# A change to a kernel

A Trainium2 kernel in raw Bass. Each change is traced through the code before it is run; then its result is given, and at the end why.

## The inputs

From the reference program:

~~~python
D_MODEL = 2048
BATCH = 1
SEQ = 128
DEPTH = 1
DEC_BATCH = 1
DEC_SEQ = 256
PAST_LEN = 128
GRID_W = 64
N_HEADS = 16
N_KV_HEADS = 4
HEAD_DIM = D_MODEL // N_HEADS
Q_WIDTH = N_HEADS * HEAD_DIM
KV_WIDTH = N_KV_HEADS * HEAD_DIM
HY_WIDTH = D_MODEL // 2
HY_SHORT_K = 3
HY_EMB_DIM = 33
HY_FILTER_HIDDEN = 64
HY_FAST_DECAY = 0.3
HY_SLOW_DECAY = 1.5
HY_DECAY_TARGET = 1e-2
N_BRANCH = 2
IN_WIDTH = Q_WIDTH + 2 * KV_WIDTH + 3 * HY_WIDTH + N_BRANCH * D_MODEL
N_EXPERTS = 16
EXPERT_FF = D_MODEL // 2
CAPACITY_FACTOR = 2
Q_BLOCK = 128
ROPE_THETA = 10000.0
NORM_EPS = 1e-6
kernel_name = 'hybrid_diffusion_attn_hyena_ec_step'
~~~

The reference program's inputs, by name, type and shape:

~~~text
x_prompt: float32 [1, 128, 2048]
x_sample: float32 [1, 256, 2048]
cache_k_ctx: float32 [1, 1, 128, 4, 128]
cache_v_ctx: float32 [1, 1, 128, 4, 128]
c: float32 [1, 2048]
c_ctx: float32 [2048]
w_ada: float32 [1, 2048, 12288]
b_ada: float32 [1, 12288]
g_pre_mix: float32 [1, 2048]
g_post_mix: float32 [1, 2048]
g_pre_ffn: float32 [1, 2048]
g_post_ffn: float32 [1, 2048]
w_in: float32 [1, 2048, 10240]
q_norm_g: float32 [1, 128]
k_norm_g: float32 [1, 128]
w_attn_o: float32 [1, 2048, 2048]
hy_conv_w: float32 [1, 3, 3072]
hy_conv_b: float32 [1, 3072]
hy_f1_w: float32 [1, 33, 64]
hy_f1_b: float32 [1, 64]
hy_sin_freq: float32 [1, 64]
hy_f2_w: float32 [1, 64, 64]
hy_f2_b: float32 [1, 64]
hy_f3_w: float32 [1, 64, 2048]
hy_skip: float32 [1, 1024]
w_hy_o: float32 [1, 1024, 2048]
w_out: float32 [1, 2048, 2048]
w_router: float32 [1, 2048, 16]
w_exp_gate: float32 [1, 16, 2048, 1024]
w_exp_up: float32 [1, 16, 2048, 1024]
w_exp_down: float32 [1, 16, 1024, 2048]
~~~

## The kernel

This version passes the check below. Parts that the changes do not touch are left out, as marked.

~~~python
from contextlib import ExitStack
import math
import numpy as np
import concourse.bass as bass
from concourse import mybir
F32 = mybir.dt.float32
ALU = mybir.AluOpType
ACT = mybir.ActivationFunctionType
AX_X = mybir.AxisListType.X
ds = bass.ds
P = 128
D = 2048
KT = D // P
NC_ = 512
HK = 8
TC, TL = 128, 256
T = TC + TL
MT = T // P
SEG = ((0, TC), (TC, T))
NH, NKV, HD = 16, 4, 128
GRP = NH // NKV
KVW = NKV * HD
HYW = D // 2
HYT = HYW // P
PAST = 128
NE = 16
FF = D // 2
CAPC, CAPL = 2 * TC // NE, 2 * TL // NE
SLOTS = CAPC + CAPL
EPS = 1e-6
SCALE = HD ** -0.5
HF = 64
HE = 33
MAGIC = 1.5 * 2.0 ** 23
TWO_PI = 2.0 * math.pi
PI_A = 6.28125
PI_B = float(np.float32(np.round((TWO_PI - PI_A) * 2 ** 20) / 2 ** 20))
PI_C = float(np.float32(TWO_PI - PI_A - PI_B))
PI_IN = 3.1415925
ADA_A = 8
SHIFT1, SCALE1, GATE1, SHIFT2, SCALE2, GATE2 = range(6)
C_COND, C_BADA, C_GPRE1, C_GPOST1, C_GPRE2, C_GPOST2, C_CW, C_CB, C_SKIP = 0, 32, 128, 144, 160, 176, 192, 264, 288
N_COLS = 296
T_ID, T_SEL2, T_SEL16, T_SLOT = 0, 128, 130, 146
N_TABS = 178
def build(nc, x_prompt, x_sample, cache_k, cache_v, cols, w_ada, w_in, qk_g, w_attn_o, f1_w, f_vec, f2_w,
# ... lines 47 to 49 left out
    with ctx:
        def sb(name, n):
            return ctx.enter_context(nc.sbuf_tensor(name, [P, n], F32))
        def sem(name):
            return ctx.enter_context(nc.semaphore(name))
        def view(t, off, *dims):
            n = int(np.prod(dims))
            v = t[:, off:off + n]
            if len(dims) == 1:
                return v
            names = "abcd"[:len(dims)]
            return v.rearrange(f"p ({' '.join(names)}) -> p {' '.join(names)}",
                               **{k: d for k, d in zip(names[1:], dims[1:])})
        ring_t = sb("ring", 4 * HK * NC_)
        RA, RB, RC = sb("RA", MT * D), sb("RB", MT * D), sb("RC", MT * D)
        RE, RF, RG = sb("RE", 2 * MT * D), sb("RF", 3072), sb("RG", 2048)
        KC = sb("KC", N_COLS + N_TABS)
        MODS = sb("MODS", 192 + 64 + 64)
        SM = sb("SM", 136)
        ring = view(ring_t, 0, 4, HK, NC_)
        col = KC[:, 0:N_COLS]
        ident = KC[:, N_COLS + T_ID:N_COLS + T_ID + P]
# ... lines 72 to 82 left out
        q_st = view(RA, 0, MT, GRP, HD)
        k_st = view(RA, 1536, 4, HD)
        v_st = view(RA, 2048, 4, HD)
        qT = view(RA, 2560, GRP, T)
        kT = view(RA, 4096, NC_)
        res = view(RA, 0, MT, D)
        hT = view(RB, 0, KT, T)
        scat = view(RB, 0, NE, T)
        xn = view(RC, 0, MT, D)
        Z = view(RC, 0, 3, 2, NC_)
# ... lines 93 to 95 left out
        oT = view(RC, 0, NH, T)
        mix = view(RC, 0, MT, D)
        facc = view(RC, 0, MT, D)
# ... lines 99 to 107 left out
        qkN = view(RE, 0, MT, D + KVW)
        vN = view(RE, 7680, 4, KVW)
        kcN = view(RE, 9728, KVW)
        prob = view(RE, 10240, 2, 2 * 384 + TC)
        sg = view(RE, 0, 2 * KT, T)
        xeT = view(RE, 0, KT, NE, SLOTS)
# ... lines 114 to 117 left out
        x_cur = view(RF, 0, KT, SLOTS)
        s_cur = view(RF, 768, T)
        hTe = view(RF, 1152, HK, SLOTS)
# ... lines 121 to 124 left out
        probT = view(RG, 1024, 896)
# ... lines 126 to 131 left out
        act_s, h_s = view(RG, 0, NC_), view(RG, 512, NC_)
        ye = view(RG, 1024, 2, NC_)
# ... lines 134 to 137 left out
        mx = view(SM, 36, 2, 3)
        nb = view(SM, 42, 2, 3)
        rs = view(SM, 48, 2, 3)
        ri = view(SM, 54, 2, 3)
# ... lines 142 to 145 left out
        PS = ctx.enter_context(nc.psum_tensor("PS", [P, 8, 512], F32))
        def bank(b, n=512, off=0, p0=0, p1=P):
            return PS[p0:p1, b, off:off + n]
        landed = [sem(f"landed{j}") for j in range(4)]
        blocks_used = sem("blocks_used")
        small_in, x_in, filt_in, dft_in, qk_in, cache_in, xres_in, wr_in = (
            sem(n) for n in ("small_in", "x_in", "filt_in", "dft_in", "qk_in", "cache_in", "xres_in", "wr_in"))
# ... lines 153 to 161 left out
        qkv_raw, q_ms, q_rstd, qk_done, v_done, rope_done = (
            sem(n) for n in ("qkv_raw", "q_ms", "q_rstd", "qk_done", "v_done", "rope_done"))
        staged, at_trq, at_qT, at_kT, at_s, at_max, at_exp, at_norm, at_trp, at_pa, at_pb, at_o, at_oc = (
            sem(n) for n in ("staged", "at_trq", "at_qT", "at_kT", "at_s", "at_max", "at_exp", "at_norm",
# ... lines 166 to 177 left out
        facc_zero, xe_st, sc_st, e_silu, e_h, e_htr, e_hT, e_yc, e_sc, e_acc = (
            sem(n) for n in ("facc_zero", "xe_st", "sc_st", "e_silu", "e_h", "e_htr", "e_hT", "e_yc", "e_sc",
                             "e_acc"))
        sumsq4, ms4, rstd4, diag2_ready, g2_bc, g2_used, y_ready = (
            sem(n) for n in ("sumsq4", "ms4", "rstd4", "diag2_ready", "g2_bc", "g2_used", "y_ready"))
        B_HY = ADA_A // 2
        B_QKV = B_HY + 6
        B_GA = B_QKV + 6
        B_GB = B_GA + 4
        B_AO = B_GB + 2
        B_HO = B_AO + 2
        B_WO = B_HO + 1
        B_EX = B_WO + 2
        def block(w, h, c):
            return w[h * HK * P:(h + 1) * HK * P, ds(c * NC_, NC_)].rearrange("(k p) n -> p k n", p=P)
        blk = ctx.enter_context(nc.Block())
        @blk.sync
        def _(sp):
            def turn(b, parts):
                for j, (w, h, c) in enumerate(parts):
                    if b is not None:
                        sp.wait_ge(blocks_used, b * 4 + (j - 3))
                    sp.dma_start(ring[:, j], block(w, h, c)).then_inc(landed[j], 16)
            turn(None, [(w_ada, 0, 0), (w_ada, 1, 0), (w_ada, 0, 1), (w_ada, 1, 1)])
            with sp.Fori(1, ADA_A // 2) as i:
                turn(i, [(w_ada, 0, 2 * i), (w_ada, 1, 2 * i), (w_ada, 0, 2 * i + 1), (w_ada, 1, 2 * i + 1)])
            for base, ada0, in0, n in ((B_HY, 8, 6, 6), (B_QKV, 14, 0, 6), (B_GA, 20, 12, 4)):
                with sp.Fori(0, n) as i:
                    turn(i + base, [(w_ada, 0, i + ada0), (w_ada, 1, i + ada0),
                                    (w_in, 0, i + in0), (w_in, 1, i + in0)])
            for base, w, c0 in ((B_GB, w_in, 16), (B_AO, w_attn_o, 0)):
                with sp.Fori(0, 2) as i:
                    turn(i + base, [(w, 0, 2 * i + c0), (w, 1, 2 * i + c0),
                                    (w, 0, 2 * i + (c0 + 1)), (w, 1, 2 * i + (c0 + 1))])
            turn(B_HO, [(w_hy_o, 0, c) for c in range(4)])
            with sp.Fori(0, 2) as i:
                turn(i + B_WO, [(w_out, 0, 2 * i), (w_out, 1, 2 * i),
                                (w_out, 0, 2 * i + 1), (w_out, 1, 2 * i + 1)])
            with sp.Fori(0, NE) as e:
                def rows(w, n_rows, h, c):
                    return w[ds(e * n_rows + h * HK * P, HK * P), c * NC_:(c + 1) * NC_] \
                        .rearrange("(k p) n -> p k n", p=P)
                for n in range(2):
                    for j, (w, h) in enumerate(((w_gate, 0), (w_up, 0), (w_gate, 1), (w_up, 1))):
                        sp.wait_ge(blocks_used, e * 12 + (4 * (B_EX + n) + j - 3))
                        sp.dma_start(ring[:, j], rows(w, D, h, n)).then_inc(landed[j], 16)
                for j in range(4):
                    sp.wait_ge(blocks_used, e * 12 + (4 * (B_EX + 2) + j - 3))
                    sp.dma_start(ring[:, j], rows(w_down, FF, 0, j)).then_inc(landed[j], 16)
            for m in range(MT):
                sp.wait_ge(y_ready, m + 1)
                dst = y_prompt if m == 0 else y_sample[(m - 1) * P:m * P, :]
                sp.dma_start(dst, res[:, m, :]).then_inc(out_done, 16)
            sp.wait_ge(out_done, 16 * (MT + 2))
        @blk.tensor
        def _(pe):
            mm, trp = nc.tensor.matmul, nc.tensor.transpose
            def ada(b, j0, rows_bank):
                for h in range(2):
                    pe.wait_ge(landed[j0 + h], b * 16 + 16)
                    for k in range(HK):
                        kk, g = h * HK + k, k % 4
                        last = mm(bank(rows_bank, p0=32 * g, p1=32 * g + 32), condS[:, kk, :],
                                  ring[:, j0 + h, k, :], start=kk < 4, stop=kk >= KT - 4)
                    last.then_inc(blocks_used, 1)
            def ada_cols(c, which):
                pe.wait_ge(rows_copied, c + 1)
                src = rowbuf if which == 0 else tmp
                for j in range(4):
                    last = mm(PS[:, 6, ds(c * 8 + 2 * j, 2)], src[:, j * P:(j + 1) * P], sel2,
                              start=True, stop=True)
                last.then_inc(cols_done, 1)
            def channels(b, j0, b0, rhs):
                for h in range(2):
                    pe.wait_ge(landed[j0 + h], b * 16 + 16)
                    for k in range(HK):
                        for c in range(4):
                            last = mm(bank(b0 + c, T), ring[:, j0 + h, k, c * P:(c + 1) * P],
                                      rhs[:, h * HK + k, :], start=(h == 0 and k == 0),
                                      stop=(h == 1 and k == HK - 1))
                    last.then_inc(blocks_used, 1)
            def tokens(b, j0, b0, lhs):
                for h in range(2):
                    pe.wait_ge(landed[j0 + h], b * 16 + 16)
                    for k in range(HK):
                        for m in range(MT):
                            last = mm(bank(b0 + m), lhs[:, h * HK + k, m * P:(m + 1) * P],
                                      ring[:, j0 + h, k, :], start=(h == 0 and k == 0),
                                      stop=(h == 1 and k == HK - 1))
                    last.then_inc(blocks_used, 1)
# ... lines 268 to 362 left out
            def scores(g, j):
                b0 = 2 * (j % 2)
                mm(bank(b0, 384), qT[:, j, TC:TC + P], kT[:, TC:], start=True, stop=True)
                mm(bank(b0, TC, 384), qT[:, j, 0:TC], kT[:, 0:TC], start=True, stop=True)
                mm(bank(b0 + 1, 384), qT[:, j, TC + P:T], kT[:, TC:], start=True, stop=True).then_inc(at_s, 1)
            with pe.Fori(0, NKV) as g:
                pe.wait_ge(staged, g + 1)
                for j in range(GRP):
                    for m in range(MT):
                        last = trp(bank(j, P, m * P), q_st[:, m, j, :], ident)
                    last.then_inc(at_trq, 1)
                for m in range(4):
                    last = trp(bank(4, P, m * P), k_st[:, m, :], ident)
                last.then_inc(at_trq, 1)
                pe.wait_ge(at_qT, g * 4 + 4)
                pe.wait_ge(at_kT, g + 1)
                scores(g, 0)
                for j in range(GRP):
                    if j + 1 < GRP:
                        if j >= 1:
                            pe.wait_ge(at_exp, g * 4 + j)
                        scores(g, j + 1)
                    pe.wait_ge(at_norm, g * 4 + (j + 1))
                    for kt in range(3):
                        for qt in range(2):
                            o = kt * 256 + qt * P
                            last = trp(bank(4 + o // 512, P, o % 512),
                                       prob[:, j % 2, qt * 384 + kt * P:qt * 384 + (kt + 1) * P], ident)
                    last = trp(bank(5, P, 256), prob[:, j % 2, 768:896], ident)
                    last.then_inc(at_trp, 1)
                    pe.wait_ge(at_pa, g * 4 + (j + 1))
                    pe.wait_ge(at_pb, g * 4 + (j + 1))
                    b = 6 + j % 2
                    if j >= 2:
                        pe.wait_ge(at_oc, g * 4 + (j - 1))
                    mm(bank(b, TC), v_st[:, 0, :], probT[:, 768:896], start=True, stop=True)
                    for kt in range(3):
                        last = mm(bank(b, TL, TC), v_st[:, 1 + kt, :], probT[:, kt * 256:(kt + 1) * 256],
                                  start=kt == 0, stop=kt == 2)
                    last.then_inc(at_o, 1)
                pe.wait_ge(at_oc, g * 4 + 4)
# ... lines 404 to 409 left out
            with pe.Fori(0, 2) as i:
                for a in range(2):
                    pe.wait_ge(gate_sig, i * 8 + (17 if a == 0 else 13))
                    channels(i + B_GB, 2 * a, 4 * a, hT)
            pe.wait_ge(gate_sig, 33)
# ... lines 415 to 433 left out
            def broadcast_gates(ready, done, used):
                for n in range(8):
                    pe.wait_ge(ready, n + 1)
                    if n >= 2:
                        pe.wait_ge(used, n - 1)
                    mm(bank(6 + n % 2), ones, diag[:, n % 2, :], start=True, stop=True).then_inc(done, 1)
# ... lines 440 to 489 left out
            pe.wait_ge(gat_ca, KT)
            pe.wait_ge(facc_zero, 1)
            with pe.Fori(0, NE) as e:
                pe.wait_ge(xe_st, e + 1)
                for n in range(2):
                    for h in range(2):
                        pe.wait_ge(landed[2 * h], e * 48 + 16 * (B_EX + n + 1))
                        pe.wait_ge(landed[2 * h + 1], e * 48 + 16 * (B_EX + n + 1))
                        for k in range(HK):
                            for u in range(2):
# ... lines 500 to 502 left out
                                if k == HK - 1:
                                    last.then_inc(blocks_used, 1)
                for n in range(2):
                    pe.wait_ge(e_h, e * 2 + (n + 1))
                    for j in range(4):
                        o, src, i_ = bank(3, SLOTS, (4 * n + j) * SLOTS), h_s[0:SLOTS, j * P:(j + 1) * P], \
                            ident[0:SLOTS, 0:SLOTS]
                        last = mm(o, src, i_, start=True, stop=True) if j == 0 else trp(o, src, i_)
                    last.then_inc(e_htr, 1)
                pe.wait_ge(e_hT, e + 1)
                for i in range(2):
                    pe.wait_ge(landed[2 * i], e * 48 + 16 * (B_EX + 3))
                    pe.wait_ge(landed[2 * i + 1], e * 48 + 16 * (B_EX + 3))
                    for k in range(HK):
                        for u in range(2):
                            last = mm(bank(2 + i, p0=64 * u, p1=64 * u + SLOTS), hTe[:, k, :],
                                      ring[:, 2 * i + u, k, :], start=k == 0, stop=k == HK - 1)
                            if k == HK - 1:
                                last.then_inc(blocks_used, 1)
                pe.wait_ge(sc_st, e + 1)
                for i in range(2):
                    pe.wait_ge(e_yc, e * 2 + (i + 1))
                    for m in range(MT):
                        for u in range(2):
                            n = (i * MT + m) * 2 + u
                            if n >= 4:
                                pe.wait_ge(e_acc, e * 12 + (n - 3))
                            mm(bank(4 + n % 4), s_cur[64 * u:64 * u + SLOTS, m * P:(m + 1) * P],
                               ye[64 * u:64 * u + SLOTS, i, :], start=True, stop=True).then_inc(e_sc, 1)
                pe.wait_ge(e_acc, e * 12 + 12)
            broadcast_gates(diag2_ready, g2_bc, g2_used)
        @blk.scalar
        def _(act):
            A = nc.scalar.activation
# ... lines 537 to 561 left out
            def rows(used, src_bank, dst):
                act.wait_ge(blocks_used, used)
                A(dst, bank(src_bank), ACT.Copy).then_inc(rows_copied, 1)
# ... lines 565 to 602 left out
            rows(4 * B_QKV + 22, 7, rowbuf)
            act.wait_ge(blocks_used, 4 * B_QKV + 24)
            for m in range(MT):
                A(vN[:, m, :], bank(m), ACT.Copy).then_inc(v_done, 1)
            act.wait_ge(v_done, MT)
            act.dma_start(state_v, vN[:, 0, :]).then_inc(out_done, 16)
            act.wait_ge(qk_done, 5)
            act.dma_start(state_k, qkN[:, 0, D:D + KVW]).then_inc(out_done, 16)
            with act.Fori(0, NKV) as g:
                for j in range(GRP):
                    act.wait_ge(at_trq, g * 5 + (j + 1))
                    A(qT[:, j, :], bank(j, T), ACT.Copy).then_inc(at_qT, 1)
                for j in range(GRP):
                    p = j % 2
                    act.wait_ge(at_max, g * 4 + (j + 1))
                    if j >= 2:
                        act.wait_ge(at_trp, g * 4 + (j - 1))
                    A(prob[:, p, 0:384], bank(2 * p, 384), ACT.Exp, bias=nb[:, p, 0:1], scale=SCALE,
                      accum_out=rs[:, p, 0:1])
                    A(prob[:, p, 384:768], bank(2 * p + 1, 384), ACT.Exp, bias=nb[:, p, 1:2], scale=SCALE,
                      accum_out=rs[:, p, 1:2])
                    A(prob[:, p, 768:896], bank(2 * p, TC, 384), ACT.Exp, bias=nb[:, p, 2:3], scale=SCALE,
                      accum_out=rs[:, p, 2:3])
                    act.drain()
                    act.nop().then_inc(at_exp, 1)
                    act.wait_ge(at_trp, g * 4 + (j + 1))
                    if j >= 1:
                        act.wait_ge(at_o, g * 4 + j)
                    A(probT[:, 0:512], bank(4), ACT.Copy).then_inc(at_pa, 1)
                    act.wait_ge(at_o, g * 4 + (j + 1))
                    A(oT[:, ds(g * 4 + j, 1), :], bank(6 + p, T), ACT.Copy).then_inc(at_oc, 1)
            act.wait_ge(at_oc, NH)
            act.dma_start(res[:, 0, :], x_prompt).then_inc(xres_in, 16)
            act.dma_start(res[:, 1:3, :], x_sample.rearrange("(m p) d -> p m d", p=P)).then_inc(xres_in, 16)
            act.wait_ge(out_done, 32)
            act.nop().then_inc(gate_sig, 1)
            with act.Fori(0, 4) as i:
                act.wait_ge(cols_done, i + 20)
                rows(i * 4 + (4 * B_GA + 2), 7, rowbuf)
                act.wait_ge(blocks_used, i * 4 + (4 * B_GA + 4))
                for j in range(4):
                    A(sg[:, ds(i * 4 + j, 1), :], bank(j, T), ACT.Sigmoid).then_inc(gate_sig, 1)
# ... lines 645 to 686 left out
            with act.Fori(0, NE) as e:
                for n in range(2):
                    act.wait_ge(blocks_used, e * 12 + (4 * (B_EX + n) + 4))
                    if n:
                        act.wait_ge(e_h, e * 2 + 1)
                    A(act_s[0:SLOTS, :], bank(n, p1=SLOTS), ACT.Silu).then_inc(e_silu, 1)
                for i in range(2):
                    act.wait_ge(blocks_used, e * 12 + (4 * (B_EX + 2) + 2 * i + 2))
                    for u in range(2):
                        last = A(ye[64 * u:64 * u + SLOTS, i, :], bank(2 + i, p0=64 * u, p1=64 * u + SLOTS),
                                 ACT.Copy)
                    last.then_inc(e_yc, 1)
            for m in range(MT):
                act.wait_ge(e_acc, 12 * NE)
                A(sq_scr, facc[:, m, :], ACT.Square, accum_out=ss[:, m:m + 1]).then_inc(sumsq4, 1)
                act.drain()
        @blk.gpsimd
        def _(pool):
            g_ = nc.gpsimd
            g_.memset(condS[:, :, :], 0.0).then_inc(cond_ready, 1)
            g_.memset(neghalf, -0.5)
            pool.drain()
            def inv_root(src_sem, n, cols_, done):
                pool.wait_ge(src_sem, n)
                g_.tensor_tensor(rstd[:, 0:cols_], ss[:, 0:cols_], neghalf[:, 0:cols_],
                                 ALU.pow).then_inc(done, 1)
            inv_root(ms1, 1, MT, rstd1)
            with pool.Fori(0, 5) as i:
                pool.wait_ge(q_ms, i + 1)
                g_.tensor_tensor(rstd, ss, neghalf, ALU.pow).then_inc(q_rstd, 1)
            pool.wait_ge(qk_done, 5)
            pool.wait_ge(v_done, MT)
            pool.wait_ge(cache_in, 32)
            with pool.Fori(0, NKV) as g:
                g_.tensor_copy(q_st[:, :, :, :].rearrange("p m j d -> p m (j d)"), qkN[:, :, ds(g * 512, 512)])
                g_.tensor_copy(k_st[:, 0:3, :], qkN[:, :, ds(g * HD + D, HD)])
                g_.tensor_copy(k_st[:, 3, :], kcN[:, ds(g * HD, HD)])
                g_.tensor_copy(v_st[:, :, :], vN[:, :, ds(g * HD, HD)])
                pool.drain()
                g_.memset(SM[:, 120:121], 0.0).then_inc(staged, 1)
                pool.wait_ge(at_o, g * 4 + 4)
            inv_root(ms2, 1, MT, rstd2)
            pool.wait_ge(mod3_read, 1)
            g_.memset(wr[:, :, :], 0.0)
            g_.memset(ones, 1.0).then_inc(wr_zero, 1)
            pool.wait_ge(wr_zero, 1)
            pool.dma_start(wr[:, :, 0:NE], w_router.rearrange("(k p) e -> p k e", p=P)).then_inc(wr_in, 16)
            inv_root(ms3, 1, MT, rstd3s)
            pool.wait_ge(gat_lv, KT)
            pool.wait_ge(gat_ca, KT)
            g_.memset(facc[:, :, :], 0.0).then_inc(facc_zero, 1)
            pool.wait_ge(sg_cp, 12)
            with pool.Fori(0, NE) as e:
                g_.tensor_copy(x_cur[:, :, :], xeT[:, :, ds(e, 1), :].rearrange("p k o s -> p k (o s)"))\
                    .then_inc(xe_st, 1)
                g_.tensor_copy(s_cur, scat[:, ds(e, 1), :].rearrange("p o t -> p (o t)")).then_inc(sc_st, 1)
                pool.wait_ge(e_sc, e * 12 + 12)
            g_.memset(ones, 1.0).then_inc(wr_zero, 1)
            inv_root(ms4, 1, MT, rstd4)
        @blk.vector
        def _(dve):
            V = nc.vector
            ts_, tt, stt = V.tensor_scalar, V.tensor_tensor, V.scalar_tensor_tensor
            def mean_square(sem_in, n_in, cols_, width, done):
                dve.wait_ge(sem_in, n_in)
                ts_(ss[:, 0:cols_], ss[:, 0:cols_], 1.0 / width, EPS, ALU.mult, ALU.add).then_inc(done, 1)
# ... lines 753 to 790 left out
            def read_mods(lo, hi, n):
                dve.wait_ge(cols_done, n)
                tt(mod[:, lo:hi, :], PS[:, 6, 2 * lo:2 * hi].rearrange("p (a c) -> p a c", c=2),
                   col[:, C_BADA + lo:C_BADA + hi].unsqueeze(2).to_broadcast([P, hi - lo, 2]), ALU.add)
                dve.drain()
            def gains(dst, part, gain, add):
                stt(out=dst, in0=mod[:, part * KT:(part + 1) * KT, :], scalar=add,
                    in1=col[:, gain:gain + KT].unsqueeze(2).to_broadcast([P, KT, 2]), op0=ALU.add, op1=ALU.mult)
# ... lines 799 to 900 left out
            dve.drain()
            V.memset(SM[:, 121:122], 0.0).then_inc(mod2_read, 1)
            with dve.Fori(0, NKV) as g:
                dve.wait_ge(at_trq, g * 5 + 5)
                V.tensor_copy(kT, bank(4)).then_inc(at_kT, 1)
                def maxima(j):
                    p = j % 2
                    dve.wait_ge(at_s, g * 4 + (j + 1))
                    V.reduce_max(mx[:, p, 0:1], bank(2 * p, 384), AX_X)
                    V.reduce_max(mx[:, p, 1:2], bank(2 * p + 1, 384), AX_X)
                    V.reduce_max(mx[:, p, 2:3], bank(2 * p, TC, 384), AX_X)
                    dve.drain()
                    ts_(nb[:, p, :], mx[:, p, :], -SCALE, None, ALU.mult).then_inc(at_max, 1)
                    dve.drain()
                maxima(0)
                for j in range(GRP):
                    p = j % 2
                    if j + 1 < GRP:
                        maxima(j + 1)
                    dve.wait_ge(at_exp, g * 4 + (j + 1))
                    V.reciprocal(ri[:, p, :], rs[:, p, :])
                    dve.drain()
                    for t, (lo, hi) in enumerate(((0, 384), (384, 768), (768, 896))):
                        last = ts_(prob[:, p, lo:hi], prob[:, p, lo:hi], ri[:, p, t:t + 1], None, ALU.mult)
                    last.then_inc(at_norm, 1)
                    dve.wait_ge(at_trp, g * 4 + (j + 1))
                    if j >= 1:
                        dve.wait_ge(at_o, g * 4 + j)
                    V.tensor_copy(probT[:, 512:896], bank(5, 384)).then_inc(at_pb, 1)
                dve.drain()
            read_mods(80, 96, 24)
            gains(gout[:, 1], GATE2, C_GPOST2, 0.0)
            dve.drain()
            V.memset(SM[:, 121:122], 0.0).then_inc(mod3_read, 1)
            dve.wait_ge(gate_sig, 33)
            V.memset(SM[:, 122:123], 0.0).then_inc(ao_done, 1)
            with dve.Fori(0, 2) as i:
                for a in range(2):
# ... lines 939 to 969 left out
            def diagonals(which, n, ready):
                c, q = n // 4, n % 4
                for j in range(4):
                    last = ts_(diag[:, n % 2, j * P:(j + 1) * P], ident,
                               gout[:, which, 4 * q + j, c:c + 1], None, ALU.mult)
                last.then_inc(ready, 1)
# ... lines 976 to 992 left out
            def over_experts(v):
                return v.unsqueeze(2).to_broadcast([P, MT, NE])
# ... lines 995 to 1030 left out
            def gated(m):
                s, o, n = (selC[:, :, :], CAPL, CAPC) if m == 0 else (selL[:, m - 1, :, :], 0, CAPL)
                for u in range(2):
                    last = tt(selG[:, :, 64 * u + o:64 * u + o + n], s,
                              aff[:, m, :].unsqueeze(2).to_broadcast([P, NE, n]), ALU.mult)
                last.then_inc(sg_ready, 1)
# ... lines 1037 to 1041 left out
            for m in (1, 2):
# ... lines 1043 to 1047 left out
                gated(m)
            dve.wait_ge(facc_zero, 1)
            dve.wait_ge(sg_cp, 12)
            with dve.Fori(0, NE) as e:
                for n in range(2):
                    dve.wait_ge(e_silu, e * 2 + (n + 1))
                    if n:
                        dve.wait_ge(e_htr, e * 2 + 1)
                    tt(h_s[0:SLOTS, :], act_s[0:SLOTS, :], bank(n, p0=64, p1=64 + SLOTS),
                       ALU.mult).then_inc(e_h, 1)
                dve.wait_ge(e_htr, e * 2 + 2)
                V.tensor_copy(hTe[:, :, :], bank(3, HK * SLOTS).rearrange("p (k s) -> p k s", k=HK))\
                    .then_inc(e_hT, 1)
                for i in range(2):
                    for m in range(MT):
                        for u in range(2):
                            n = (i * MT + m) * 2 + u
                            q = slice((2 * i + u) * NC_, (2 * i + u + 1) * NC_)
                            dve.wait_ge(e_sc, e * 12 + (n + 1))
                            tt(facc[:, m, q], facc[:, m, q], bank(4 + n % 4), ALU.add).then_inc(e_acc, 1)
                dve.drain()
# ... lines 1069 to 1080 left out
    def dft(L):
        ang = np.pi * (2 * np.arange(L)[None, :] + 1) * np.arange(L)[:, None] / (2 * L)
        return np.cos(ang), np.sin(ang)
# ... lines 1084 to 1091 left out
    def positions(L):
        t = np.linspace(0.0, 1.0, L, dtype=f32)
        bands = (HE - 1) // 2
        w = (f32(TWO_PI) * np.arange(L, dtype=f32) / f32(L)).astype(f32)
        f = np.linspace(1e-4, bands - 1, bands, dtype=f32)
        ang = (w[:, None] * f[None, :]).astype(f32)
        z = np.concatenate([t[:, None], np.cos(ang), -np.sin(ang)], axis=-1).astype(f32)
        lo, hi = math.log(1e-2) / 1.5, math.log(1e-2) / 0.3
        deltas = np.abs(np.linspace(lo, hi, HYW, dtype=f32))
        return z, np.exp(-t[:, None] * deltas[None, :]).astype(f32)
# ... lines 1102 to 1115 left out
def kernel(**inputs):
# ... lines 1117 to 1119 left out
    def columns(v):
        return np.asarray(v).reshape(-1, P).T
# ... lines 1122 to 1141 left out
    for name, v in ins:
        arrays[f"in_{name}"] = np.ascontiguousarray(v)
        args.append(nc.dram_tensor(f"in_{name}", v.shape, F32, kind="ExternalInput").ap())
    for name, shape in outs:
        args.append(nc.dram_tensor(f"out_{name}", shape, F32, kind="ExternalOutput").ap())
# ... lines 1147 to 1151 left out
~~~

## The check

Each version is built for the chip and then run in the instruction-level simulator with its race detector on. The run must end, and the outputs must be finite and agree with the reference within bounds. A version can fail by a data race, a semaphore race, a deadlock, NaN or inf, wrong values, a read of memory that it has not written, or a refusal by the build. The simulator fills memory that was never written with NaN and refuses most reads of bytes that still belong to an earlier tile.

## Change 1, to the kernel above

~~~diff
--- before.py
+++ after.py
@@ -80,11 +80,10 @@
         rot = view(RA, 512, 2, 2, 2, HD)
         gain_b = view(RA, 1536, 2, HD)
         t_a, t_b = view(RA, 1792, NC_), view(RA, 2304, NC_)
-        q_st = view(RA, 0, MT, GRP, HD)
-        k_st = view(RA, 1536, 4, HD)
-        v_st = view(RA, 2048, 4, HD)
-        qT = view(RA, 2560, GRP, T)
-        kT = view(RA, 4096, NC_)
+        kT = view(RA, 0, NKV, T + PAST)
+        q_st = view(RA, 2048, 2, MT, HD)
+        qT = view(RA, 2816, 2, T)
+        v_st = view(RA, 3584, 4, HD)
         res = view(RA, 0, MT, D)
         hT = view(RB, 0, KT, T)
         scat = view(RB, 0, NE, T)
@@ -129,7 +128,7 @@
         lgr = view(RG, 512, T)
         selC = view(RG, 512, NE, CAPC)
         aT, wk, cum = view(RG, 896, T), view(RG, 1280, T), view(RG, 1664, T)
-        act_s, h_s = view(RG, 0, NC_), view(RG, 512, NC_)
+        act_s, h_s = view(RF, 1536, NC_), view(RG, 0, 2, NC_)
         ye = view(RG, 1024, 2, NC_)
         ss = view(SM, 0, 12)
         neghalf = view(SM, 124, 12)
@@ -161,8 +160,8 @@
             sem(n) for n in ("u_ready", "u_tr", "u_cp", "u_dft", "z_ready", "z_inv", "yh_done"))
         qkv_raw, q_ms, q_rstd, qk_done, v_done, rope_done = (
             sem(n) for n in ("qkv_raw", "q_ms", "q_rstd", "qk_done", "v_done", "rope_done"))
-        staged, at_trq, at_qT, at_kT, at_s, at_max, at_exp, at_norm, at_trp, at_pa, at_pb, at_o, at_oc = (
-            sem(n) for n in ("staged", "at_trq", "at_qT", "at_kT", "at_s", "at_max", "at_exp", "at_norm",
+        q_staged, v_staged, at_trk, at_kT, at_trq, at_qT, at_s, at_max, at_exp, at_norm, at_trp, at_pa, at_pb, at_o, at_oc = (
+            sem(n) for n in ("q_staged", "v_staged", "at_trk", "at_kT", "at_trq", "at_qT", "at_s", "at_max", "at_exp", "at_norm",
                              "at_trp", "at_pa", "at_pb", "at_o", "at_oc"))
         mod2_read, gate_sig, ao_done, ho_done, mod3_read = (
             sem(n) for n in ("mod2_read", "gate_sig", "ao_done", "ho_done", "mod3_read"))
@@ -360,47 +359,58 @@
                 tokens(i + B_QKV, 2, 0, hT)
                 ada_cols(i + 14, 0)
             pe.wait_ge(mod2_read, 1)
-            def scores(g, j):
-                b0 = 2 * (j % 2)
-                mm(bank(b0, 384), qT[:, j, TC:TC + P], kT[:, TC:], start=True, stop=True)
-                mm(bank(b0, TC, 384), qT[:, j, 0:TC], kT[:, 0:TC], start=True, stop=True)
-                mm(bank(b0 + 1, 384), qT[:, j, TC + P:T], kT[:, TC:], start=True, stop=True).then_inc(at_s, 1)
-            with pe.Fori(0, NKV) as g:
-                pe.wait_ge(staged, g + 1)
+            pe.wait_ge(cache_in, 32)
+            for g in range(NKV):
+                for m in range(4):
+                    src = kcN[:, g * HD:(g + 1) * HD] if m == 3 else qkN[:, m, D + g * HD:D + (g + 1) * HD]
+                    last = trp(bank(g, P, m * P), src, ident)
+                last.then_inc(at_trk, 1)
+            def queries(h, j):
+                pe.wait_ge(q_staged, h + 1)
+                for m in range(MT):
+                    last = trp(bank(6, P, m * P), q_st[:, j % 2, m, :], ident)
+                last.then_inc(at_trq, 1)
+            def scores(h, g, j):
+                b0, p = 2 * (j % 2), j % 2
+                keys = kT[:, ds(g, 1), :].rearrange("p o t -> p (o t)")
+                pe.wait_ge(at_qT, h + 1)
+                mm(bank(b0, 384), qT[:, p, TC:TC + P], keys[:, TC:], start=True, stop=True)
+                mm(bank(b0, TC, 384), qT[:, p, 0:TC], keys[:, 0:TC], start=True, stop=True)
+                mm(bank(b0 + 1, 384), qT[:, p, TC + P:T], keys[:, TC:], start=True, stop=True).then_inc(at_s, 1)
+            def step(g, j, more):
+                h = g * 4 + j
+                pe.wait_ge(at_norm, h + 1)
+                for kt in range(3):
+                    for qt in range(2):
+                        o = kt * 256 + qt * P
+                        trp(bank(4 + o // 512, P, o % 512),
+                            prob[:, j % 2, qt * 384 + kt * P:qt * 384 + (kt + 1) * P], ident)
+                trp(bank(5, P, 256), prob[:, j % 2, 768:896], ident).then_inc(at_trp, 1)
+                if more or j + 2 < GRP:
+                    scores(h + 2, g + (j + 2) // GRP, j)
+                if j == 0:
+                    pe.wait_ge(v_staged, g + 1)
+                pe.wait_ge(at_pa, h + 1)
+                pe.wait_ge(at_pb, h + 1)
+                mm(bank(7, TC), v_st[:, 0, :], probT[:, 768:896], start=True, stop=True)
+                for kt in range(3):
+                    last = mm(bank(7, TL, TC), v_st[:, 1 + kt, :], probT[:, kt * 256:(kt + 1) * 256],
+                              start=kt == 0, stop=kt == 2)
+                last.then_inc(at_o, 1)
+                if more or j + 3 < GRP:
+                    queries(h + 3, j + 3)
+            queries(0, 0)
+            pe.wait_ge(at_kT, NKV)
+            scores(0, 0, 0)
+            queries(1, 1)
+            scores(1, 0, 1)
+            queries(2, 2)
+            with pe.Fori(0, NKV - 1) as g:
                 for j in range(GRP):
-                    for m in range(MT):
-                        last = trp(bank(j, P, m * P), q_st[:, m, j, :], ident)
-                    last.then_inc(at_trq, 1)
-                for m in range(4):
-                    last = trp(bank(4, P, m * P), k_st[:, m, :], ident)
-                last.then_inc(at_trq, 1)
-                pe.wait_ge(at_qT, g * 4 + 4)
-                pe.wait_ge(at_kT, g + 1)
-                scores(g, 0)
-                for j in range(GRP):
-                    if j + 1 < GRP:
-                        if j >= 1:
-                            pe.wait_ge(at_exp, g * 4 + j)
-                        scores(g, j + 1)
-                    pe.wait_ge(at_norm, g * 4 + (j + 1))
-                    for kt in range(3):
-                        for qt in range(2):
-                            o = kt * 256 + qt * P
-                            last = trp(bank(4 + o // 512, P, o % 512),
-                                       prob[:, j % 2, qt * 384 + kt * P:qt * 384 + (kt + 1) * P], ident)
-                    last = trp(bank(5, P, 256), prob[:, j % 2, 768:896], ident)
-                    last.then_inc(at_trp, 1)
-                    pe.wait_ge(at_pa, g * 4 + (j + 1))
-                    pe.wait_ge(at_pb, g * 4 + (j + 1))
-                    b = 6 + j % 2
-                    if j >= 2:
-                        pe.wait_ge(at_oc, g * 4 + (j - 1))
-                    mm(bank(b, TC), v_st[:, 0, :], probT[:, 768:896], start=True, stop=True)
-                    for kt in range(3):
-                        last = mm(bank(b, TL, TC), v_st[:, 1 + kt, :], probT[:, kt * 256:(kt + 1) * 256],
-                                  start=kt == 0, stop=kt == 2)
-                    last.then_inc(at_o, 1)
-                pe.wait_ge(at_oc, g * 4 + 4)
+                    step(g, j, True)
+            for j in range(GRP):
+                step(NKV - 1, j, False)
+            pe.wait_ge(at_oc, NH)
             with pe.Fori(0, 4) as i:
                 ada(i + B_GA, 0, 7)
                 pe.wait_ge(gate_sig, i * 4 + 1)
@@ -489,8 +499,18 @@
             pe.wait_ge(gat_lv, KT)
             pe.wait_ge(gat_ca, KT)
             pe.wait_ge(facc_zero, 1)
+            def scatter(base, i, m):
+                t = i * MT + m
+                if m == 0:
+                    pe.wait_ge(e_yc, base * 2 + (i + 1))
+                for u in range(2):
+                    n = 2 * t + u
+                    pe.wait_ge(e_acc, base * 12 + (n + 1))
+                    mm(bank(4 + n % 4), s_cur[64 * u:64 * u + SLOTS, m * P:(m + 1) * P],
+                       ye[64 * u:64 * u + SLOTS, i, :], start=True, stop=True).then_inc(e_sc, 1)
             with pe.Fori(0, NE) as e:
                 pe.wait_ge(xe_st, e + 1)
+                pe.wait_ge(sc_st, e + 1)
                 for n in range(2):
                     for h in range(2):
                         pe.wait_ge(landed[2 * h], e * 48 + 16 * (B_EX + n + 1))
@@ -502,34 +522,33 @@
                                           stop=(h == 1 and k == HK - 1))
                                 if k == HK - 1:
                                     last.then_inc(blocks_used, 1)
+                        t = 2 * n + h
+                        scatter(e, t // MT, t % MT)
                 for n in range(2):
+                    if n == 1:
+                        scatter(e, 1, 1)
+                        scatter(e, 1, 2)
                     pe.wait_ge(e_h, e * 2 + (n + 1))
                     for j in range(4):
-                        o, src, i_ = bank(3, SLOTS, (4 * n + j) * SLOTS), h_s[0:SLOTS, j * P:(j + 1) * P], \
+                        o, src, i_ = bank(2 + n, SLOTS, j * SLOTS), h_s[0:SLOTS, n, j * P:(j + 1) * P], \
                             ident[0:SLOTS, 0:SLOTS]
                         last = mm(o, src, i_, start=True, stop=True) if j == 0 else trp(o, src, i_)
                     last.then_inc(e_htr, 1)
-                pe.wait_ge(e_hT, e + 1)
+                pe.wait_ge(e_hT, e * 2 + 1)
                 for i in range(2):
                     pe.wait_ge(landed[2 * i], e * 48 + 16 * (B_EX + 3))
                     pe.wait_ge(landed[2 * i + 1], e * 48 + 16 * (B_EX + 3))
                     for k in range(HK):
+                        if i == 0 and k == HK // 2:
+                            pe.wait_ge(e_hT, e * 2 + 2)
                         for u in range(2):
                             last = mm(bank(2 + i, p0=64 * u, p1=64 * u + SLOTS), hTe[:, k, :],
                                       ring[:, 2 * i + u, k, :], start=k == 0, stop=k == HK - 1)
                             if k == HK - 1:
                                 last.then_inc(blocks_used, 1)
-                pe.wait_ge(sc_st, e + 1)
-                for i in range(2):
-                    pe.wait_ge(e_yc, e * 2 + (i + 1))
-                    for m in range(MT):
-                        for u in range(2):
-                            n = (i * MT + m) * 2 + u
-                            if n >= 4:
-                                pe.wait_ge(e_acc, e * 12 + (n - 3))
-                            mm(bank(4 + n % 4), s_cur[64 * u:64 * u + SLOTS, m * P:(m + 1) * P],
-                               ye[64 * u:64 * u + SLOTS, i, :], start=True, stop=True).then_inc(e_sc, 1)
-                pe.wait_ge(e_acc, e * 12 + 12)
+            pe.wait_ge(sc_st, NE + 1)
+            for t in range(2 * MT):
+                scatter(NE, t // MT, t % MT)
             broadcast_gates(diag2_ready, g2_bc, g2_used)
         @blk.scalar
         def _(act):
@@ -608,29 +627,40 @@
             act.dma_start(state_v, vN[:, 0, :]).then_inc(out_done, 16)
             act.wait_ge(qk_done, 5)
             act.dma_start(state_k, qkN[:, 0, D:D + KVW]).then_inc(out_done, 16)
-            with act.Fori(0, NKV) as g:
+            for g in range(0, NKV, 2):
+                act.wait_ge(at_trk, g + 1)
+                A(kT[:, g, :], bank(g), ACT.Copy).then_inc(at_kT, 1)
+            def queries(h, j):
+                act.wait_ge(at_trq, h + 1)
+                A(qT[:, j % 2, :], bank(6, T), ACT.Copy).then_inc(at_qT, 1)
+            def exponentials(h, j):
+                p = j % 2
+                act.wait_ge(at_max, h + 1)
+                for t, (lo, hi) in enumerate(((0, 384), (384, 768), (768, 896))):
+                    src = (bank(2 * p, 384), bank(2 * p + 1, 384), bank(2 * p, TC, 384))[t]
+                    A(prob[:, p, lo:hi], src, ACT.Exp, bias=nb[:, p, t:t + 1], scale=SCALE,
+                      accum_out=rs[:, p, t:t + 1])
+                act.drain()
+                act.nop().then_inc(at_exp, 1)
+            def step(g, j, more):
+                h = g * 4 + j
+                act.wait_ge(at_trp, h + 1)
+                A(probT[:, 0:512], bank(4), ACT.Copy).then_inc(at_pa, 1)
+                if more or j + 1 < GRP:
+                    exponentials(h + 1, j + 1)
+                act.wait_ge(at_o, h + 1)
+                A(oT[:, ds(h, 1), :], bank(7, T), ACT.Copy).then_inc(at_oc, 1)
+                if more or j + 3 < GRP:
+                    queries(h + 3, j + 3)
+            queries(0, 0)
+            queries(1, 1)
+            exponentials(0, 0)
+            queries(2, 2)
+            with act.Fori(0, NKV - 1) as g:
                 for j in range(GRP):
-                    act.wait_ge(at_trq, g * 5 + (j + 1))
-                    A(qT[:, j, :], bank(j, T), ACT.Copy).then_inc(at_qT, 1)
-                for j in range(GRP):
-                    p = j % 2
-                    act.wait_ge(at_max, g * 4 + (j + 1))
-                    if j >= 2:
-                        act.wait_ge(at_trp, g * 4 + (j - 1))
-                    A(prob[:, p, 0:384], bank(2 * p, 384), ACT.Exp, bias=nb[:, p, 0:1], scale=SCALE,
-                      accum_out=rs[:, p, 0:1])
-                    A(prob[:, p, 384:768], bank(2 * p + 1, 384), ACT.Exp, bias=nb[:, p, 1:2], scale=SCALE,
-                      accum_out=rs[:, p, 1:2])
-                    A(prob[:, p, 768:896], bank(2 * p, TC, 384), ACT.Exp, bias=nb[:, p, 2:3], scale=SCALE,
-                      accum_out=rs[:, p, 2:3])
-                    act.drain()
-                    act.nop().then_inc(at_exp, 1)
-                    act.wait_ge(at_trp, g * 4 + (j + 1))
-                    if j >= 1:
-                        act.wait_ge(at_o, g * 4 + j)
-                    A(probT[:, 0:512], bank(4), ACT.Copy).then_inc(at_pa, 1)
-                    act.wait_ge(at_o, g * 4 + (j + 1))
-                    A(oT[:, ds(g * 4 + j, 1), :], bank(6 + p, T), ACT.Copy).then_inc(at_oc, 1)
+                    step(g, j, True)
+            for j in range(GRP):
+                step(NKV - 1, j, False)
             act.wait_ge(at_oc, NH)
             act.dma_start(res[:, 0, :], x_prompt).then_inc(xres_in, 16)
             act.dma_start(res[:, 1:3, :], x_sample.rearrange("(m p) d -> p m d", p=P)).then_inc(xres_in, 16)
@@ -697,7 +727,7 @@
                                  ACT.Copy)
                     last.then_inc(e_yc, 1)
             for m in range(MT):
-                act.wait_ge(e_acc, 12 * NE)
+                act.wait_ge(e_acc, 12 * NE + 16)
                 A(sq_scr, facc[:, m, :], ACT.Square, accum_out=ss[:, m:m + 1]).then_inc(sumsq4, 1)
                 act.drain()
         @blk.gpsimd
@@ -717,14 +747,24 @@
             pool.wait_ge(qk_done, 5)
             pool.wait_ge(v_done, MT)
             pool.wait_ge(cache_in, 32)
-            with pool.Fori(0, NKV) as g:
-                g_.tensor_copy(q_st[:, :, :, :].rearrange("p m j d -> p m (j d)"), qkN[:, :, ds(g * 512, 512)])
-                g_.tensor_copy(k_st[:, 0:3, :], qkN[:, :, ds(g * HD + D, HD)])
-                g_.tensor_copy(k_st[:, 3, :], kcN[:, ds(g * HD, HD)])
-                g_.tensor_copy(v_st[:, :, :], vN[:, :, ds(g * HD, HD)])
-                pool.drain()
-                g_.memset(SM[:, 120:121], 0.0).then_inc(staged, 1)
-                pool.wait_ge(at_o, g * 4 + 4)
+            def queries(h, j, wait=True):
+                if wait:
+                    pool.wait_ge(at_trq, h - 1)
+                g_.tensor_copy(q_st[:, j % 2, :, :], qkN[:, :, ds(h * HD, HD)]).then_inc(q_staged, 1)
+            def values(g, wait=True):
+                if wait:
+                    pool.wait_ge(at_o, g * 4)
+                g_.tensor_copy(v_st[:, :, :], vN[:, :, ds(g * HD, HD)]).then_inc(v_staged, 1)
+            for h in range(GRP):
+                queries(h, h, h >= 2)
+            values(0, False)
+            for j in range(GRP):
+                queries(4 + j, j)
+            with pool.Fori(1, NKV - 1) as g:
+                values(g)
+                for j in range(GRP):
+                    queries(g * 4 + (4 + j), j)
+            values(NKV - 1)
             inv_root(ms2, 1, MT, rstd2)
             pool.wait_ge(mod3_read, 1)
             g_.memset(wr[:, :, :], 0.0)
@@ -734,13 +774,23 @@
             inv_root(ms3, 1, MT, rstd3s)
             pool.wait_ge(gat_lv, KT)
             pool.wait_ge(gat_ca, KT)
-            g_.memset(facc[:, :, :], 0.0).then_inc(facc_zero, 1)
+            g_.memset(facc[:, :, :], 0.0)
             pool.wait_ge(sg_cp, 12)
-            with pool.Fori(0, NE) as e:
-                g_.tensor_copy(x_cur[:, :, :], xeT[:, :, ds(e, 1), :].rearrange("p k o s -> p k (o s)"))\
+            g_.memset(s_cur, 0.0).then_inc(facc_zero, 1)
+            g_.memset(ye[:, :, :], 0.0).then_inc(e_yc, 2)
+            pool.wait_ge(facc_zero, 1)
+            g_.memset(SM[:, 120:121], 0.0).then_inc(sc_st, 1)
+            g_.tensor_copy(x_cur[:, :, :], xeT[:, :, 0:1, :].rearrange("p k o s -> p k (o s)")).then_inc(xe_st, 1)
+            def scatter_matrix(e):
+                pool.wait_ge(e_sc, e * 12 + 12)
+                g_.tensor_copy(s_cur, scat[:, ds(e, 1), :].rearrange("p o t -> p (o t)")).then_inc(sc_st, 1)
+            with pool.Fori(0, NE - 1) as e:
+                scatter_matrix(e)
+                pool.wait_ge(blocks_used, e * 12 + (4 * (B_EX + 2)))
+                g_.tensor_copy(x_cur[:, :, :], xeT[:, :, ds(e + 1, 1), :].rearrange("p k o s -> p k (o s)"))\
                     .then_inc(xe_st, 1)
-                g_.tensor_copy(s_cur, scat[:, ds(e, 1), :].rearrange("p o t -> p (o t)")).then_inc(sc_st, 1)
-                pool.wait_ge(e_sc, e * 12 + 12)
+            scatter_matrix(NE - 1)
+            pool.wait_ge(e_htr, 2 * NE)
             g_.memset(ones, 1.0).then_inc(wr_zero, 1)
             inv_root(ms4, 1, MT, rstd4)
         @blk.vector
@@ -900,34 +950,41 @@
             gains(gout[:, 0], GATE1, C_GPOST1, 0.0)
             dve.drain()
             V.memset(SM[:, 121:122], 0.0).then_inc(mod2_read, 1)
-            with dve.Fori(0, NKV) as g:
-                dve.wait_ge(at_trq, g * 5 + 5)
-                V.tensor_copy(kT, bank(4)).then_inc(at_kT, 1)
-                def maxima(j):
-                    p = j % 2
-                    dve.wait_ge(at_s, g * 4 + (j + 1))
-                    V.reduce_max(mx[:, p, 0:1], bank(2 * p, 384), AX_X)
-                    V.reduce_max(mx[:, p, 1:2], bank(2 * p + 1, 384), AX_X)
-                    V.reduce_max(mx[:, p, 2:3], bank(2 * p, TC, 384), AX_X)
-                    dve.drain()
-                    ts_(nb[:, p, :], mx[:, p, :], -SCALE, None, ALU.mult).then_inc(at_max, 1)
-                    dve.drain()
-                maxima(0)
+            for g in range(1, NKV, 2):
+                dve.wait_ge(at_trk, g + 1)
+                V.tensor_copy(kT[:, g, :], bank(g)).then_inc(at_kT, 1)
+            def maxima(h, j):
+                p = j % 2
+                dve.wait_ge(at_s, h + 1)
+                V.reduce_max(mx[:, p, 0:1], bank(2 * p, 384), AX_X)
+                V.reduce_max(mx[:, p, 1:2], bank(2 * p + 1, 384), AX_X)
+                V.reduce_max(mx[:, p, 2:3], bank(2 * p, TC, 384), AX_X)
+                dve.drain()
+                ts_(nb[:, p, :], mx[:, p, :], -SCALE, None, ALU.mult).then_inc(at_max, 1)
+            def normalise(h, j):
+                p = j % 2
+                dve.wait_ge(at_exp, h + 1)
+                V.reciprocal(ri[:, p, :], rs[:, p, :])
+                dve.drain()
+                for t, (lo, hi) in enumerate(((0, 384), (384, 768), (768, 896))):
+                    last = ts_(prob[:, p, lo:hi], prob[:, p, lo:hi], ri[:, p, t:t + 1], None, ALU.mult)
+                last.then_inc(at_norm, 1)
+            def step(g, j, more):
+                h = g * 4 + j
+                dve.wait_ge(at_trp, h + 1)
+                V.tensor_copy(probT[:, 512:896], bank(5, 384)).then_inc(at_pb, 1)
+                if more or j + 2 < GRP:
+                    maxima(h + 2, j)
+                if more or j + 1 < GRP:
+                    normalise(h + 1, j + 1)
+            maxima(0, 0)
+            maxima(1, 1)
+            normalise(0, 0)
+            with dve.Fori(0, NKV - 1) as g:
                 for j in range(GRP):
-                    p = j % 2
-                    if j + 1 < GRP:
-                        maxima(j + 1)
-                    dve.wait_ge(at_exp, g * 4 + (j + 1))
-                    V.reciprocal(ri[:, p, :], rs[:, p, :])
-                    dve.drain()
-                    for t, (lo, hi) in enumerate(((0, 384), (384, 768), (768, 896))):
-                        last = ts_(prob[:, p, lo:hi], prob[:, p, lo:hi], ri[:, p, t:t + 1], None, ALU.mult)
-                    last.then_inc(at_norm, 1)
-                    dve.wait_ge(at_trp, g * 4 + (j + 1))
-                    if j >= 1:
-                        dve.wait_ge(at_o, g * 4 + j)
-                    V.tensor_copy(probT[:, 512:896], bank(5, 384)).then_inc(at_pb, 1)
-                dve.drain()
+                    step(g, j, True)
+            for j in range(GRP):
+                step(NKV - 1, j, False)
             read_mods(80, 96, 24)
             gains(gout[:, 1], GATE2, C_GPOST2, 0.0)
             dve.drain()
@@ -1048,24 +1105,33 @@
                 gated(m)
             dve.wait_ge(facc_zero, 1)
             dve.wait_ge(sg_cp, 12)
+            V.memset(SM[:, 121:122], 0.0).then_inc(e_acc, 4)
+            def accumulate(turn, i, m):
+                for u in range(2):
+                    n = (i * MT + m) * 2 + u
+                    q = slice((2 * i + u) * NC_, (2 * i + u + 1) * NC_)
+                    dve.wait_ge(e_sc, turn * 12 + (n + 1))
+                    tt(facc[:, m, q], facc[:, m, q], bank(4 + n % 4), ALU.add).then_inc(e_acc, 1)
+            def products(e, n):
+                dve.wait_ge(e_silu, e * 2 + (n + 1))
+                tt(h_s[0:SLOTS, n, :], act_s[0:SLOTS, :], bank(n, p0=64, p1=64 + SLOTS), ALU.mult).then_inc(e_h, 1)
+            def products_to_columns(e, n):
+                dve.wait_ge(e_htr, e * 2 + (n + 1))
+                V.tensor_copy(hTe[:, 4 * n:4 * n + 4, :],
+                              bank(2 + n, 4 * SLOTS).rearrange("p (k s) -> p k s", k=4)).then_inc(e_hT, 1)
             with dve.Fori(0, NE) as e:
-                for n in range(2):
-                    dve.wait_ge(e_silu, e * 2 + (n + 1))
-                    if n:
-                        dve.wait_ge(e_htr, e * 2 + 1)
-                    tt(h_s[0:SLOTS, :], act_s[0:SLOTS, :], bank(n, p0=64, p1=64 + SLOTS),
-                       ALU.mult).then_inc(e_h, 1)
-                dve.wait_ge(e_htr, e * 2 + 2)
-                V.tensor_copy(hTe[:, :, :], bank(3, HK * SLOTS).rearrange("p (k s) -> p k s", k=HK))\
-                    .then_inc(e_hT, 1)
-                for i in range(2):
-                    for m in range(MT):
-                        for u in range(2):
-                            n = (i * MT + m) * 2 + u
-                            q = slice((2 * i + u) * NC_, (2 * i + u + 1) * NC_)
-                            dve.wait_ge(e_sc, e * 12 + (n + 1))
-                            tt(facc[:, m, q], facc[:, m, q], bank(4 + n % 4), ALU.add).then_inc(e_acc, 1)
-                dve.drain()
+                accumulate(e, 0, 0)
+                accumulate(e, 0, 1)
+                products(e, 0)
+                accumulate(e, 0, 2)
+                accumulate(e, 1, 0)
+                products(e, 1)
+                products_to_columns(e, 0)
+                accumulate(e, 1, 1)
+                accumulate(e, 1, 2)
+                products_to_columns(e, 1)
+            for t in range(2 * MT):
+                accumulate(NE, t // MT, t % MT)
             mean_square(sumsq4, MT, MT, D, ms4)
             dve.wait_ge(rstd4, 1)
             dve.wait_ge(wr_zero, 2)
~~~

### Trace

1. Hunks in order.
- RA views: `kT` 0..2048, `q_st` 2048..2816, `qT` 2816..3584, `v_st` 3584..4096; `k_st` goes.
- `act_s` moves to RF 1536..2048; `h_s` becomes two slots, RG 0..1024.
- Semaphores: `staged` becomes `q_staged`, `v_staged`, `at_trk`.
- PE attention: K is transposed from `qkN`/`kcN` into banks 0..3. Queries use bank 6, scores 0..3, prob transposes 4/5 and PV bank 7.
- PE experts: scatter is delayed by one expert; h transposes go to banks 2/3.
- ACT: new attention pipeline; final wait `12 * NE + 16`.
- Pool: new staging, zeroed `s_cur`/`ye`, prefetch of `x_cur`.
- DVE: odd `kT` copies, new pipeline, `e_acc` primed by 4, interleaved accumulation.

2. RA sizes. `kT` is 4·512 = 2048 words, `q_st` 2·3·128 = 768, `qT` 2·384 = 768, `v_st` 512. The views do not overlap and end at 4096 < 6144. The old rope scratch `t_b` spans 2304..2816. Does the pool overwrite it early? Pool still runs `pool.wait_ge(qk_done, 5)`, and the old `v_st` at 2048..2560 overlapped the same scratch under that wait. The producer of `qk_done` is in an omitted part.

3. K transposes. The bytes of `qkN` come from rope. PE waits `mod2_read`, which DVE raises after its drain; the rope lines themselves are omitted. `kcN` is covered by `pe.wait_ge(cache_in, 32)`. All four banks are read out before scores, by `pe.wait_ge(at_kT, NKV)`, with ACT giving 2 increments and DVE 2. A wait for the total of 4 needs both.

4. What held banks 0..2 before the K transposes? `tokens(i + B_QKV, 2, 0, hT)` at i=5 leaves V there, and ACT evacuates it with `A(vN[:, m, :], bank(m), ACT.Copy).then_inc(v_done, 1)`. Formerly PE's first transpose waited for `staged`, raised by pool only after `pool.wait_ge(v_done, MT)`. The new first writes, `trp(bank(g, P, m * P), src, ident)`, wait only for `mod2_read` and `cache_in`. Does either imply `v_done` = 3?

5. Follow `mod2_read`. The last `ada_cols(i + 14, 0)` at i=5 has c=19 and waits `rows_copied` ≥ 20. ACT supplies the row copy with `rows(4 * B_QKV + 22, 7, rowbuf)`, printed before the three V copies. PE then raises `cols_done`, DVE reads bank 6, forms gains, drains and raises `mod2_read`. That chain leaves ACT before the V copies. K rope depends on an earlier projection. ACT's wait for `blocks_used` 4·B_QKV+24 orders V's matmuls before its copies, but tells PE nothing afterwards. `cache_in` is issued in an unprinted place; sync and pool are printed whole around it and do not issue it, and a DMA count carries nothing about a later ACT copy. Thus no printed edge orders ACT's reads of banks 0..2 against PE's new writes there. The Trainium skill's PSUM page makes a TensorE write alongside a ScalarE read in one bank and quadrant a collision, whatever the columns. An omitted DVE line could still wait for `v_done`; none is printed.

6. Query pipeline. Pool's query h=2 waits `at_trq` ≥ 1 and h=15 waits 14, so each slot was transposed first. PE's `queries(h + 3, ...)` reuses bank 6 after `scores(h + 2)` waited `at_qT` ≥ h+3. ACT rewrites `qT[(h+3)%2]` after `at_trq` h+4, issued behind `scores(h+1)` on in-order matmuls. Closed for h=0, 5 and 12.

7. Score banks. `scores(h+2)` reuses the banks of h. PE waited `at_norm` h+1, which follows DVE's `at_exp` wait, and the maxima precede the exponentials. `prob` slot: exp(h+1) follows ACT's earlier wait for `at_trp` ≥ h, raised by the transposes of h-1. `rs` is rewritten only after `at_max` from a later DVE instruction. All closed.

8. Bank 7 has no direct `at_oc` wait inside the loop. PV(h+1) waits `at_pa` h+2, and ACT issues that copy after the oT(h) copy. The Trainium skill's PSUM page calls ScalarE's queue strict FIFO, so that closes. `probT` is rewritten after `at_trp` h+1, issued behind PV(h-1). `v_st` for g=1 waits `at_o` ≥ 4. PE's h=4 needs `v_staged` 2; pool gets there after query 7 (`at_trq` ≥ 6), issued by PE at h=2. No cycle.

9. Expert scatter, e=0: `s_cur` and `ye` are zeroed, `e_yc`=2, `sc_st`=1, `e_acc`=4. Scatters n=0..3 need `e_acc` 1..4, n=4 needs 5 and n=11 needs 12. DVE accumulates (0,0) and (0,1) before product 0, then (0,2) and (1,0), so PE reaches its `e_h` wait. At e=1, `sc_st` ≥ 2 and `e_yc` ≥ 3 select expert 0's data. The tail needs `sc_st` 17 = 1+15+1. The total of `e_acc` is 4+12·17 = 208 = 12·16+16.

10. Is `e_yc` mixed between pool and ACT? ACT's first increment follows expert 0's down projection, and PE had already waited for 2. No wait can be met by the wrong increment. `ye` is rewritten after PE's previous scatters, all ahead of the down projection's `blocks_used`.

11. Banks 2/3. Transposes of expert e follow `e_yc` ≥ 2e+2, so ACT has copied both. The down projection into bank 2 follows `e_hT` 2e+1, into bank 3 `e_hT` 2e+2 at k=4. `x_cur` prefetch waits `e * 12 + (4 * (B_EX + 2))`, the end of both gate/up passes. `act_s` starts cleanly at 1536, where `hTe` ends; other RF tenants are omitted. Pool's last `ones` memset gains `e_htr` ≥ 32.

12. Weighing. The expert rotation and the attention steady state close. The one open access is the first K transpose into banks 0..2 against ACT's V copies, whose only printed guard went with `staged`. It is met at the start of attention, and a detector that follows semaphore order would report it whatever the timing. An unprinted DVE wait is the chief way out. The forecast is a PSUM race.

Verdict before the run: it fails with a data race (chance of passing: 36 in 100).

### Result

The version failed with a data race.

~~~text
PsumBankConflict: PSUM bank conflict (core 0): PE WRITE(PS) and the earlier Activation READ(PS) both use PSUM bank 0, partitions 0-31, and nothing orders them: the earlier instruction is Activation instruction #91 and engine PE is only synchronized with Activation instructions through #90.
Prior Instruction I-2761 : ACT Activation wait:S[blocks_used]>=64 out=[dt.float32@RE_set+7680:[[12288, 128], [1, 512]]] in=[dt.float32@PS_set:[[4096, 128], [1, 512]], 0, 1, 0] func=ActivationFunctionType.Copy  update:S[v_done]++1
Current Instruction I-1086 :  PE Matmult wait:S[cache_in]>=32 out=[dt.float32@PS_set:[[4096, 128], [1, 128]]] in=[dt.float32@KC_set+296:[[474, 128], [1, 128]], dt.float32@RE_set+2048:[[12288, 128], [1, 128]]] start_tensor_calc=True stop_tensor_calc=True is_transpose=True tile_size=(128, 128) tile_position=(0, 0) 
~~~

## Trying a fix

Steps 4 and 5 name this fault: Activation #91, I-2761, the first V copy out of bank 0, against PE's first K transpose I-1086, whose waits end at `cache_in`. The repair must order the transposes after all `MT` copies; `v_done` already counts them.

~~~diff
--- before.py
+++ after.py
@@ -360,4 +360,5 @@
                 ada_cols(i + 14, 0)
             pe.wait_ge(mod2_read, 1)
+            pe.wait_ge(v_done, MT)
             pe.wait_ge(cache_in, 32)
             for g in range(NKV):
~~~

`v_done` reaches 3 only with the third V copy, so banks 0 to 2 are free when PE transposes K. ACT makes those copies after `blocks_used` counts that PE has already raised, so the wait brings no cycle. The attention and expert counts close on paper. The remaining risk is a fault hidden behind this one: RF, RG and RA tenants on omitted lines, such as `ones` beside `h_s` or `ye`. A pass is more likely than not. Chance of passing: 80 in 100.

The patched version passed the check.

The run confirms that the wait removes the race, brings no deadlock, and hides no second fault the check can see; the patched version was not run on a chip. It cures the fault. It gives up only the overlap of the first K transposes with the V copies. Bank 3 takes no V, so the group g=3 waits without that need. The forecast's doubt about `ones` and the RF, RG and RA tenants guessed at left-out lines.

## Why change 1 failed

The rule comes from the message and the Trainium skill's PSUM page: a TensorE write and a ScalarE read in one bank and quadrant must be ordered. Before the change, PE's first write to these banks waited for `staged`, which pool raised only after `pool.wait_ge(v_done, MT)`.

By that page an overlap on a chip raises `PSUM_COLLISION` and spoils the read. A transpose landing before the copy would also replace V with K. Harm needs that timing (not run).

The trace in hindsight. The forecast before the first run was right, and by the real cause. Steps 4 and 5 decided the case, and both hold.

The recount agrees: 1+15+1 = 17 for `sc_st`, 4+12·17 = 208 for `e_acc`, and `hTe` ends at 1152+8·48 = 1536.

Step 12 left open "An unprinted DVE wait". The message settles it, since PE is synchronized only through #90. Steps 2, 3, 5 and 11 leaned on left-out lines: the producer of `qk_done`, the rope, the issue of the cache load and the other RF tenants. The patched version differs by one wait, so the attention and expert closings of steps 6 to 11 also stand in a version that passes.

To carry over. When a change lets PE read its operands directly and drops a staging semaphore, list every wait that stood behind that semaphore. Then check that each PSUM bank PE writes next is still ordered after the other engines' last access to it.
